# A change to a kernel

A Trainium2 kernel in raw Bass. Each change is traced through the code before it is run; then its result is given, and at the end why.

## The inputs

From the reference program:

~~~python
D_MODEL = 1024
BATCH = 1
SEQ = 128
DEPTH = 2
DEC_BATCH = 1
DEC_SEQ = 512
PAST_LEN = 128
GRID_W = 64
N_HEADS = 8
HEAD_DIM = 64
W_ATT = N_HEADS * HEAD_DIM
NA_ROWS = 8
NA_COLS = 16
NA_SPAN = 2 * NA_COLS
ROPE_BASE = 10000.0
Q_BLOCK = 128
W_CONV = 512
CONV_K = 31
W_POOL = 512
POOL_WINDOWS = (2, 4, 8, 16)
POOL_GROUP = W_POOL // len(POOL_WINDOWS)
W_SGU = 512
SGU_GROUPS = 4
SGU_GROUP_W = W_SGU // SGU_GROUPS
SGU_CHUNK = 128
N_BRANCH = 4
BRANCH_W = 512
N_EXPERTS = 16
EC_CAPACITY = 2
D_EXPERT = 1024
EPS = 1e-6
NEG_INF = -1e30
IN_SIZES = (W_ATT, W_ATT, W_ATT, 2 * W_CONV, W_POOL, W_SGU, W_SGU, N_BRANCH * D_MODEL)
D_IN = sum(IN_SIZES)
IN_SPLITS = tuple(int(s) for s in np.cumsum(IN_SIZES)[:-1])
kernel_name = "hybrid_diffusion_parallel_mixer_step"
_drawn_inputs = setup_inputs
def setup_inputs(seed: int = 0) -> dict:
    key = jax.random.key(seed)
    ks = iter(jax.random.split(key, 40))
    nrm = lambda shape, s: jax.random.normal(next(ks), shape, jnp.float32) * s
    D = D_MODEL
    return {
        'x_prompt': nrm((BATCH, SEQ, D), 1.0),
        'x_sample': nrm((DEC_BATCH, DEC_SEQ, D), 1.0),
        'cache_k': nrm((DEC_BATCH, DEPTH, N_HEADS, PAST_LEN, HEAD_DIM), 1.0),
        'cache_v': nrm((DEC_BATCH, DEPTH, N_HEADS, PAST_LEN, HEAD_DIM), 1.0),
        'c': nrm((DEC_BATCH, D), 1.0),
        'c_ctx': nrm((D,), 1.0),
        'w_ada': nrm((DEPTH, D, 6 * D), 0.5 * D ** -0.5),
        'b_ada': nrm((DEPTH, 6 * D), 0.02),
        'norm1_g': 1.0 + nrm((DEPTH, D), 0.02),
        'w_in': nrm((DEPTH, D, D_IN), D ** -0.5),
        'rpb': nrm((DEPTH, N_HEADS, 2 * NA_ROWS - 1, 2 * NA_COLS - 1), 0.1),
        'conv_w': nrm((DEPTH, CONV_K, W_CONV), CONV_K ** -0.5),
        'conv_b': nrm((DEPTH, W_CONV), 0.02),
        'conv_ln_g': 1.0 + nrm((DEPTH, W_CONV), 0.02),
        'conv_ln_b': nrm((DEPTH, W_CONV), 0.02),
        'pool_w': nrm((DEPTH, len(POOL_WINDOWS), POOL_GROUP, POOL_GROUP), POOL_GROUP ** -0.5),
        'pool_scale': 1.0 + nrm((DEPTH, W_POOL), 0.02),
        'sgu_ln_g': 1.0 + nrm((DEPTH, W_SGU), 0.02),
        'sgu_ln_b': nrm((DEPTH, W_SGU), 0.02),
        'sgu_w': nrm((DEPTH, SGU_GROUPS, SGU_CHUNK, SGU_CHUNK), SGU_CHUNK ** -0.5),
        'sgu_b': 1.0 + nrm((DEPTH, SGU_GROUPS, SGU_CHUNK), 0.02),
        'w_branch': nrm((DEPTH, N_BRANCH, BRANCH_W, D), BRANCH_W ** -0.5),
        'w_out': nrm((DEPTH, D, D), D ** -0.5),
        'norm2_g': 1.0 + nrm((DEPTH, D), 0.02),
        'w_router': nrm((DEPTH, D, N_EXPERTS), D ** -0.5),
        'w1': nrm((DEPTH, N_EXPERTS, D, D_EXPERT), D ** -0.5),
        'w3': nrm((DEPTH, N_EXPERTS, D, D_EXPERT), D ** -0.5),
        'w2': nrm((DEPTH, N_EXPERTS, D_EXPERT, D), D_EXPERT ** -0.5),
        'final_g': 1.0 + nrm((D,), 0.02),
    }
def setup_inputs(seed=0):
    import zlib
    import numpy as np
    out = dict(_drawn_inputs(seed))
    spreads = {}
    factors = {'cache_k': 3.915,
     'cache_v': 3.288,
     'norm1_g': 2.902,
     'rpb': 8.0,
     'conv_b': 7.116,
     'conv_ln_g': 8.0,
     'conv_ln_b': 21.395,
     'pool_scale': 8.0,
     'sgu_ln_g': 8.0,
     'sgu_ln_b': 8.0,
     'sgu_b': 8.0,
     'norm2_g': 6.863,
     'final_g': 7.448}
    for name, (base, spread) in spreads.items():
        noise = np.random.default_rng([zlib.crc32(name.encode()), seed]).standard_normal(out[name].shape)
        drawn = base * np.exp(spread * noise) if base else spread * noise
        out[name] = __import__('jax').numpy.asarray(drawn.astype(out[name].dtype))
    for name, factor in factors.items():
        out[name] = (out[name] * factor).astype(out[name].dtype)
    return out
~~~

## The kernel

This version passes the check below. Parts that the changes do not touch are left out, as marked.

~~~python
from contextlib import ExitStack
import numpy as np
import concourse.bass as bass
from concourse import mybir
F32 = mybir.dt.float32
U32 = mybir.dt.uint32
ALU = mybir.AluOpType
ACT = mybir.ActivationFunctionType
AX = mybir.AxisListType.X
P = 128
LAYERS = 2
D = 1024
KC = D // P
LAT, CTX = 512, 128
TOK = LAT + CTX
HALF = TOK // 2
TT = TOK // P
HEADS, HD = 8, 64
# ... lines 19 to 21 left out
BC = BW // P
# ... lines 23 to 29 left out
NE = 16
CAPL, CAPC = 2 * LAT // NE, 2 * CTX // NE
CAP = CAPL + CAPC
HALVES = 2 * NE
EPS = 1e-6
NEG = -1e30
SLOTS = 3
WIDE = 48
# ... lines 38 to 41 left out
PHASES = ("conv0", "conv1", "pool", "u", "v", "q", "k", "val")
# ... lines 43 to 47 left out
for _l in range(LAYERS):
    TILES.append([])
    for _name in PHASES:
        _n = ada_phase(_l, _name)
        TILES[_l] += [(_name, 0)] + ([("ada", _n)] if _n is not None else []) \
            + [(_name, _m) for _m in range(1, 5 if _name == "v" else 4)]
TILE_AT = [{_t: _n for _n, _t in enumerate(_tiles)} for _tiles in TILES]
MIX_ORDER = []
for _l in range(LAYERS):
    _order = [("ada", _n) for _n in range(ADA_EARLY[0])] if _l == 0 else []
    for _name in PHASES:
        _n = ada_phase(_l, _name)
        _order += [(_name, 0)] + ([("ada", _n)] if _n is not None else [])
    for _n in GATE_ORDER:
        _order += [("gate", 2 * _n), ("branch", _n), ("gate", 2 * _n + 1)]
    MIX_ORDER.append(_order + [("out", 0), ("out", 1)])
# ... lines 64 to 70 stand in the diff
    MIX_AT.append(_at)
    _at += len(MIX_ORDER[_l]) + (len(NEXT_ADA) if _l == 0 else 0)
    EXP_AT.append(_at)
    _at += EXP_BLOCKS * NE
BLOCK_AT = [{_b: MIX_AT[_l] + _n for _n, _b in enumerate(MIX_ORDER[_l])} for _l in range(LAYERS)]
for _n, _b in enumerate(NEXT_ADA):
    BLOCK_AT[1][_b] = EXP_AT[0] - len(NEXT_ADA) + _n
def tile_count(phase, m):
    return sum(name != "ada" for name, _ in TILES[0][:TILE_AT[0][phase, m] + 1])
def staged_before(l, n):
    return l * -(-(EXP_BLOCKS * NE - SLOTS - (n - SLOTS) % STAGES) // STAGES) + (n - SLOTS) // STAGES
# ... lines 82 to 86 left out
SQ_AT, ADD_AT, NORM_AT = {}, {}, {}
# ... lines 88 to 92 left out
    if _key[0] != "conv":
        NORM_AT[_key] = _norm
        _norm += 1
PER_LAYER = dict(
    x_stored=16, x_back=16, params_in=16, cache_in=32, ffn_zeroed=32, pads_zero=1,
    tile_done=33, conv_sig=8, conv_in=8, pool_in=8, u_ready=4, zv_ready=5, q_in=8, k_in=8, v_in=8,
    conv_summed=1, conv_mean=1, conv_centred=8, conv_var=1, conv_norm=6, conv_ready=4,
    pool_d=4, poolw_done=4, pool_ready=8, sgu_norm=5, sgu_mixed=4, sgu_ready=4, turned=8, roped=8,
    v_turned=5, v_tok=5, prob_pad=1, bias_built=24,
    s_done=20, s_ready=40, p_exp=40, p_norm=40, p_turned=40, pt_ready=40, o_done=20, o_ready=8,
# ... lines 103 to 109 stand in the diff
    for name, n in parts:
        out[name] = at
        at += n
    return out, at
PAR, NPAR = _layout([("b_ada", 48), ("g1", KC), ("g2", KC), ("conv_b", BC), ("conv_g", BC),
                     ("conv_beta", BC), ("pool_scale", BC), ("conv_w", BC * TAPS), ("router", KC * NE),
                     ("pool_w", BW), ("sgu_w", BW), ("sgu_g", BW), ("sgu_beta", BW), ("sgu_b", BW)])
CON, NCON = _layout([("cos", LAT), ("sin", LAT), ("ident", P), ("ones", P), ("perm", P),
                     ("mask", 3 * 32), ("edge", 4 * 2 * 8), ("final_g", KC)])
def group_major(ap):
# ... lines 120 to 122 left out
def step_kernel(nc, a):
    with ExitStack() as ctx:
        def sb(name, n):
            return ctx.enter_context(nc.sbuf_tensor(name, [P, n], F32))
        def sem(name):
            return ctx.enter_context(nc.semaphore(name))
# ... lines 129 to 132 left out
        region_b = sb("region_b", 3 * BC * TOK + BC * 656)
        region_r = sb("region_r", 7168)
# ... lines 135 to 138 left out
        rstd = sb("rstd", 656)
# ... lines 140 to 143 left out
        PS = [ctx.enter_context(nc.psum_tensor(f"ps{i}", [P, 2, 512], F32)) for i in range(4)]
# ... lines 145 to 156 left out
        br_att = region_b[:, 0:2560].rearrange("p (c t) -> p c t", c=BC)
        br_pool = region_b[:, 2560:5120].rearrange("p (c t) -> p c t", c=BC)
        br_sgu = region_b[:, 5120:7680].rearrange("p (c t) -> p c t", c=BC)
        br_conv = region_b[:, 7680:7680 + BC * 656].rearrange("p (c t) -> p c t", c=BC)
        YP = CPAD + LAT + CPAD + CTX + CPAD
        ypad = region_b[:, 0:BC * YP].rearrange("p (b t) -> p b t", b=BC)
        vT = br_att
        ada_row = region_x[:, 0:1024].rearrange("p (b n) -> p b n", b=2)
        ada_row_next = region_r[:, 6016:7040].rearrange("p (b n) -> p b n", b=2)
        mod_next = sig[:, 0:96].rearrange("p (c g) -> p c g", g=2)
        ada_part = small[:, 80:112].rearrange("p (m g c) -> p m g c", m=4, g=4)
        zp = region_r[:, 0:4 * PLEN].rearrange("p (c t) -> p c t", c=BC)
        zp_flat = region_r[:, 0:4 * PLEN]
        psum_a = region_r[:, 4 * PLEN:5 * PLEN]
        psum_b = region_r[:, 5 * PLEN:6 * PLEN]
# ... lines 172 to 174 left out
        k_rot = region_r[:, 0:2048].rearrange("p (c t) -> p c t", c=PAIRS)
        val = region_r[:, 2048:4608].rearrange("p (t c) -> p t c", t=TT)
        ck = region_r[:, 4608:5120].rearrange("p (c t) -> p c t", c=PAIRS)
        cv = region_r[:, 5120:5632]
        bias_m = region_r[:, 5632:7168].rearrange("p (b v s) -> p b v s", b=2, v=3)
        bias_w = rstd[:, 0:ROWS * WIDE].rearrange("p (r s) -> p r s", r=ROWS)
        prob = sq[:, 0:2 * 448].rearrange("p (b s) -> p b s", b=2)
        prob_t = [[sig[:, TOK + c * P:TOK + (c + 1) * P] for c in range(4)],
                  [sq[:, 896 + c * P:896 + (c + 1) * P] for c in range(3)] + [sig[:, TOK + 512:TOK + 640]]]
        gate = sig[:, 0:TOK]
        gv = region_x[:, 2560:5120].rearrange("p (t c) -> p t c", t=TT)
        mixed = region_x[:, 1920:2560]
        nmax, rsum, rinv = small[:, 0:2], small[:, 2:4], small[:, 4:6]
        stats6 = small[:, 8:38].rearrange("p (t s) -> p t s", t=TT)
        stats2 = small[:, 38:48].rearrange("p (t s) -> p t s", t=TT)
        vroot = small[:, 48:53]
        merged = region_x[:, :].rearrange("p (k t) -> p k t", k=KC)
# ... lines 192 to 197 stand in the diff
        xs = region_r[:, 0:KC * CAP].rearrange("p (k c) -> p k c", k=KC)
        HC = 4 * CAP
        sil = [region_r[:, 3200 + b * HC:3200 + (b + 1) * HC] for b in range(2)]
        xs_next = region_r[:, 3840:3840 + KC * CAP]
        act = region_r[:, 4608:4608 + KC * CAP].rearrange("p (f c) -> p f c", f=KC)
        yT = region_r[:, 5632:5632 + HC].rearrange("p (k c) -> p k c", k=4)
        logit_row = region_r[:, 2560:3200].rearrange("p (b t) -> p b t", b=2)
        affW = region_r[0:NE, 640:1280]
        best = region_r[0:NE, 1280:1280 + CAP]
        best_at = region_r[0:NE, 1408:1408 + CAP]
        aff = rstd[:, 0:80].rearrange("p (t e) -> p t e", t=TT)
# ... lines 209 to 214 stand in the diff
        stage_in = [sem(f"stage_in{i}") for i in range(STAGES)]
        start_in, cond_in, cond_ready = sem("start_in"), sem("cond_in"), sem("cond_ready")
        stored, kv_stored, bias_in = sem("stored"), sem("kv_stored"), sem("bias_in")
        rows_in, rows_added = sem("rows_in"), [sem("rows_added0"), sem("rows_added1")]
        out_ready = sem("out_ready")
        names = """x_stored x_back params_in cache_in ffn_zeroed dve_step pool_step
            squared square_used norm_sum var_ready root_ready xr_ready h_ready hc_ready ada_rows ada_row_in ada_turned ada_part_in ada_half mod_sum mod_ready
            tile_done conv_sig conv_in pool_in u_ready zv_ready q_in k_in v_in
            pads_zero conv_summed conv_mean conv_centred conv_var conv_norm conv_ready
            pool_d poolw_done pool_ready sgu_norm sgu_mixed sgu_ready turned roped
            v_turned v_tok prob_pad bias_built
            s_done s_ready p_exp p_norm p_turned pt_ready o_done o_ready
# ... lines 227 to 233 stand in the diff
        def linker(eng, own):
            n = {}
            def inc(ins, name=own, by=1):
                n[name] = n.get(name, 0) + by
                ins.then_inc(S[name], by)
                return n[name]
            def link(ins, name=own):
                eng.wait_ge(S[name], inc(ins, name))
            return link, inc
        def needs(eng, l):
            def need(name, n):
                eng.wait_ge(S[name], l * PER_LAYER[name] + n)
            return need
        @block.sync
        def _(sp):
# ... lines 249 to 255 left out
            for l in range(LAYERS):
                if l:
                    for half in range(2):
                        sp.wait_ge(S[f"ffn_in{half}"], 16 * l)
# ... lines 260 to 265 left out
                def load_stage(n):
# ... lines 267 to 269 left out
                    at = (n - SLOTS) % STAGES
                    sp.dma_start(stage[at], expert_block(n)).then_inc(stage_in[at], 16)
# ... lines 272 to 276 left out
                if l == 0:
                    for n, b in enumerate(NEXT_ADA):
# ... lines 279 to 284 left out
                for n in range(SLOTS + 3, EXP_BLOCKS * NE):
# ... lines 286 to 292 left out
        def _(pe):
# ... lines 294 to 305 left out
            def columns(split):
                return ((0, 0, HALF), (1, HALF, TOK)) if split == "half" else ((0, 0, LAT), (1, LAT, TOK))
# ... lines 308 to 311 left out
            def norm_sum(key):
                pe.wait_ge(S["square_used"], ADD_AT[key] + KC - 1)
                over_partitions(PS[2], rstd, columns("half"), S["norm_sum"])
# ... lines 315 to 317 left out
            def layer(l):
# ... lines 319 to 321 left out
                def evacuated(name, m):
# ... lines 323 to 325 left out
                    signal, each = {"pool": ("pool_in", 2), "u": ("u_ready", 1), "v": ("zv_ready", 1), "q": ("q_in", 2),
                                    "k": ("k_in", 2), "val": ("v_in", 2)}[name]
                    return signal, each * (m + 1)
# ... lines 329 to 338 left out
                def project(w, m, split):
                    ps = tile_slot()
                    for k in range(KC):
                        if tile[0] == 1:
                            h_chunk("in", l, k)
                        for b, t0, t1 in columns(split):
                            args = dict(start=k == 0, stop=k == KC - 1)
                            at = (ps[:, b, 0:t1 - t0], w[:, k, m * P:(m + 1) * P], h[:, k, t0:t1])
                            last = (pe.matmul if (k, b) == (KC - 1, 1) else mm)(*at, **args)
# ... lines 348 to 364 left out
                def ada_beside(phase, m):
                    n = ada_phase(l, phase)
                    if n is not None and m == 0:
                        ada_rows(l, n, tile_slot())
                    if n is not None and m == 1:
# ... lines 370 to 382 left out
                for phase, split in (("conv0", "group"), ("conv1", "group"), ("pool", "group"), ("u", "half")):
# ... lines 384 to 388 left out
                def conv_sum(done):
                    over_partitions(PS[3], rstd, ((0, 0, LAT), (1, CCTX, CLEN)), S[done])
# ... lines 391 to 457 left out
                def scores(u):
# ... lines 459 to 467 left out
                    if cb is None:
# ... lines 469 to 481 left out
                def turn_probs(u, hb):
# ... lines 483 to 485 left out
                    for i, (c0, _, _) in enumerate(key_chunks(units[u][1])):
                        last = pe.transpose(PS[2][:, 1, i * P:(i + 1) * P], prob[:, hb, c0:c0 + P], ident)
                    last.then_inc(S["p_turned"], 1)
                def weigh_values(u):
# ... lines 490 to 493 left out
                    if cb is None and m + 1 < PAIRS:
                        need("s_ready", 2 * u + 3)
                    chunks = key_chunks(cb)
                    for i, (_, n, src) in enumerate(chunks):
                        for hb in range(2):
                            rows, cols = slice(hb * HD, (hb + 1) * HD), slice((2 * m + hb) * HD, (2 * m + hb + 1) * HD)
                            out = PS[2][rows, 0, 384:512] if cb is None else PS[3][rows, 0, cb * P:(cb + 1) * P]
# ... lines 501 to 520 left out
                for o, n in enumerate(GATE_ORDER):
                    base = block_at["gate", 2 * n]
                    split = "group" if n == 1 else "half"
# ... lines 524 to 589 left out
                for k in range(KC):
                    h_chunk("mix", l, k)
                    at = PAR["router"] + k * NE
                    grp = slice(32 * (k % 4), 32 * (k % 4) + 32)
                    for b, t0, t1 in columns("half"):
                        last = (mm if (k, b) < (KC - 1, 1) else pe.matmul)(
                            PS[3][grp, b, 0:HALF], params[:, at:at + 32], h[:, k, t0:t1], start=k < 4, stop=k >= 4,
# ... lines 597 to 613 left out
                for t in range(TT):
                    last = pe.transpose(PS[2][0:NE, t // 4, (t % 4) * P:(t % 4 + 1) * P], aff[:, t, :], ident)
# ... lines 616 to 620 left out
                next_ada(("turn", 3))
                turn_h2(4)
                next_ada(("rows", 4), ("turn", 4), ("rows", 5), ("turn", 5))
                need("best_found", 1)
                pe.transpose(PS[3][0:CAP, 0, 0:NE], best, ident[0:NE, 0:NE])
                pe.transpose(PS[3][0:CAP, 0, NE:2 * NE], best_at, ident[0:NE, 0:NE]).then_inc(S["best_turned"], 1)
                a_ps, b_ps = PS[0][:, 0, 0:HC], PS[0][:, 1, 0:HC]
                y_ps, yt_ps = PS[1][:, 0, 0:HC], PS[3][:, 0, :]
                def turn(*args):
                    ins = pe.transpose(*args)
# ... lines 631 to 638 stand in the diff
                    last.then_inc(S["rows_turned"], 1)
                def turn_y(j):
                    need("y_copied", j + 2)
                    need("y_scaled", j + 2)
                    for k in range(4):
                        last = (pe.transpose if k == 3 else turn)(
                            yt_ps[0:CAP, k * P:(k + 1) * P], yT[:, k, :], ident)
                    last.then_inc(S["y_turned"], 1)
                def expert_block(n, turns, ps, moving, done):
                    w = weights(EXP_AT[l] + n, turns)
                    for m in range(4):
                        for k in range(KC):
                            for at in range(0, P, WCOLS):
                                z = (m, k, at) == (3, KC - 1, P - WCOLS)
                                ins = (pe.matmul if z else mm)(
                                    ps[at:at + WCOLS, m * CAP:(m + 1) * CAP],
                                    w[:, k, m * P + at:m * P + at + WCOLS], moving[:, k, :],
                                    start=k == 0, stop=k == KC - 1, tile_position=(0, at))
                    ins.then_inc(S[done], 1)
                    read(EXP_AT[l] + n)
                def expert_half(i, n, turns, second):
                    need("xs_ready", i + 1 if type(i) is not int or i else 2)
                    if type(i) is not int or i:
                        need("sil_ready", i)
# ... lines 663 to 669 stand in the diff
                    if second:
# ... lines 671 to 678 stand in the diff
                    expert_half(i, FIRST_BLOCKS, i - 2, True)
                for b in range(LAST_BLOCKS):
                    turn_y(HALVES - 3 + b)
                    need("act_ready", HALVES)
                    expert_block(FIRST_BLOCKS + LOOP_BLOCKS + b, 0, y_ps, act, "y_done")
                turn_y(HALVES - 1)
                need("xs_parked", HALVES)
                for k in range(KC):
                    if k % 4 == 0:
                        need(f"ffn_in{k // 4}", 16)
                    if k >= 2:
                        need("ffn_added", 2 * (k - 1))
                    for t in range(TT):
                        last = pe.transpose(PS[k % 2][:, t // 4, (t % 4) * P:(t % 4 + 1) * P],
                                            ffn_tok[:, t, k * P:(k + 1) * P], ident)
# ... lines 694 to 700 left out
        def _(sc):
# ... lines 702 to 706 left out
            def square(key, k, src, n):
                if k >= 3:
                    sc.wait_ge(S["square_used"], ADD_AT[key] + k - 2)
                dst = sq2[:, k % 2, 0:n] if k else rstd[:, 0:n]
# ... lines 711 to 714 left out
            def modulate(l, norm):
                at = KC * NORM_AT["mix" if norm else "in", l]
                sc.wait_ge(S["mod_ready"], 2 * l + norm + 1)
                for k in range(KC):
                    sc.wait_ge(S["xr_ready"], at + k + 1)
# ... lines 720 to 730 left out
            def layer(l):
# ... lines 732 to 735 left out
                def ada_between(phase, m):
                    n = ada_phase(l, phase)
                    if n is not None and m < 2:
# ... lines 739 to 743 left out
                if l == 0:
# ... lines 745 to 750 left out
                    root(1, rstd[:, 0:TOK])
# ... lines 752 to 760 left out
                for half in range(2):
                    sc.dma_start(a["ffn"][:, :, half * 512:(half + 1) * 512], zp_flat[:, 0:2560].rearrange("p (t d) -> p t d", t=TT))\
# ... lines 763 to 799 left out
                sc.activation(rstd[:, 0:CLEN], rstd[:, 0:CLEN], ACT.Sqrt).then_inc(S["root_ready"], 1)
# ... lines 801 to 828 left out
                def exp_scores(u, hb):
                    need("s_ready", 2 * u + hb + 1)
                    lo = 320 if units[u][1] is None else 64
# ... lines 832 to 880 left out
                root(3 * l + 3, rstd[:, 0:TOK])
# ... lines 882 to 894 left out
                sc.activation(affT[:, 0:LAT], PS[2][0:NE, 0, :], ACT.Copy).then_inc(S["aff_copied"], 1)
                sc.activation(affT[:, LAT:TOK], PS[2][0:NE, 1, 0:CTX], ACT.Copy).then_inc(S["aff_copied"], 1)
                def h_rows_out(t):
                    need("h2_turned", t + 1)
                    sc.activation(h_tok[:, t, :].rearrange("p (b d) -> p b d", b=2), PS[0][:, :, :],
                                  ACT.Copy).then_inc(S["h2_tok"], 1)
                    need("h2_tok", t + 1)
                    sc.dma_start(a["h_tok"][t * P:(t + 1) * P, :], h_tok[:, t, :]).then_inc(S["h2_stored"], 16)
# ... lines 903 to 907 left out
                    ada_rows_in(l + 1, 3, PS[1], ada_row_next)
                h_rows_out(2)
                h_rows_out(3)
                if l + 1 < LAYERS:
                    ada_parts_in(l + 1, 3, PS[1])
                h_rows_out(4)
                if l + 1 < LAYERS:
                    for n in range(4, ADA_EARLY[1]):
                        ada_rows_in(l + 1, n, PS[1], ada_row_next)
                        ada_parts_in(l + 1, n, PS[1])
                def scale_y(j):
# ... lines 919 to 925 stand in the diff
                sc.sem_inc(S["y_scaled"], 2)
                for i in range(HALVES):
                    need("a_done", i + 1)
                    if i >= 2:
                        need("act_ready", i // 2 * 2)
                    sc.activation(sil[i % 2], PS[0][:, 0, 0:HC], ACT.Silu).then_inc(S["sil_ready"], 1)
                    if i >= 3:
                        scale_y(i - 3)
                    n = (blocks_of(i)[2] or 0) + SLOTS
                    if SLOTS < n < EXP_BLOCKS * NE:
                        at, slot = (n - SLOTS) % STAGES, (EXP_AT[l] + n) % SLOTS
                        sc.wait_ge(stage_in[at], 16 * (staged_before(l, n) + 1))
                        sc.wait_ge(slot_used[slot], first_in_slot(EXP_AT[l] + n) + 1)
                        sc.activation(ring[:, slot * 4096:(slot + 1) * 4096], stage[at], ACT.Copy)\
                            .then_inc(slot_loaded[slot], 16)
# ... lines 941 to 948 stand in the diff
                    need("ffn_added", 2 * (k + 1))
                    square(("in", l + 1), k, x[:, k, :], TOK)
                root(3 * l + 4, rstd[:, 0:TOK])
            for l in range(LAYERS):
                layer(l)
        @block.vector
        def _(v):
            link, inc = linker(v, "dve_step")
            def add_square(key, k, n):
                v.wait_ge(S["squared"], SQ_AT[key] + k + 1)
                link(v.tensor_tensor(rstd[:, 0:n], rstd[:, 0:n], sq2[:, k % 2, 0:n], ALU.add), "square_used")
            def inverse_root(key, roots):
                v.wait_ge(S["norm_sum"], NORM_AT[key] + 1)
                inc(v.tensor_scalar(rstd[:, 0:TOK].rearrange("p (b t) -> p b t", b=2), PS[2][:, :, 0:HALF],
                                    1.0 / D, EPS, ALU.mult, ALU.add), "var_ready")
                v.wait_ge(S["root_ready"], roots)
                link(v.reciprocal(rstd[:, 0:TOK], rstd[:, 0:TOK]))
            def normalise(key, roots):
                inverse_root(key, roots)
                for k in range(KC):
                    v.tensor_tensor(h[:, k, :], x[:, k, :], rstd[:, 0:TOK], ALU.mult).then_inc(S["xr_ready"], 1)
            def modulation(l, norm, g, raw):
                n0, n1 = (0, 4 * ADA_EARLY[l]) if norm == 0 else (4 * ADA_EARLY[l], 48)
                v.wait_ge(S["mod_sum"], ADA_BLOCKS * l + n1 // 4)
                link(v.tensor_tensor(mod3[:, n0:n1, :], raw[:, n0:n1, :],
                                     par("b_ada", 48)[:, n0:n1].unsqueeze(2).broadcast_to([P, n1 - n0, 2]), ALU.add))
                link(v.scalar_tensor_tensor(msc[:, norm], mod3[:, 24 * norm + 8:24 * norm + 16, :], 1.0,
                                            par(g, KC).unsqueeze(2).broadcast_to([P, KC, 2]), ALU.add, ALU.mult),
                     "mod_ready")
            def layer(l):
# ... lines 979 to 997 left out
                for c in range(BC):
                    cw = par("conv_w", BC * TAPS)[:, c * TAPS:(c + 1) * TAPS]
                    yp, acc = ypad[:, c, :], br_conv[:, c, 0:CLEN]
                    link(v.tensor_scalar(acc, yp[:, 0:CLEN], cw[:, 0:1], par("conv_b", BC)[:, c:c + 1], ALU.mult, ALU.add))
                    for tap in range(1, TAPS):
                        if c < BC - 1 and tap == (TAPS - 1, TAPS // 2, TAPS // 3)[c]:
                            conv_input(c + 1)
                        link(v.scalar_tensor_tensor(acc, yp[:, tap:tap + CLEN], cw[:, tap:tap + 1], acc, ALU.mult, ALU.add))
                link(v.tensor_tensor(rstd[:, 0:CLEN], br_conv[:, 0, 0:CLEN], br_conv[:, 1, 0:CLEN], ALU.add))
                link(v.tensor_tensor(rstd[:, 0:CLEN], rstd[:, 0:CLEN], br_conv[:, 2, 0:CLEN], ALU.add))
                link(v.tensor_tensor(rstd[:, 0:CLEN], rstd[:, 0:CLEN], br_conv[:, 3, 0:CLEN], ALU.add), "conv_summed")
                need("conv_mean", 1)
                for c in range(BC):
                    for b, t0, t1 in ((0, 0, LAT), (1, CCTX, CLEN)):
                        v.scalar_tensor_tensor(br_conv[:, c, t0:t1], PS[3][:, b, 0:t1 - t0], -1.0 / BW,
                                               br_conv[:, c, t0:t1], ALU.mult, ALU.add).then_inc(S["conv_centred"], 1)
# ... lines 1014 to 1016 left out
                link(v.memset(rstd[:, LAT:CCTX], 1.0))
                for b, t0, t1 in ((0, 0, LAT), (1, CCTX, CLEN)):
                    link(v.tensor_scalar(rstd[:, t0:t1], PS[3][:, b, 0:t1 - t0], 1.0 / BW, EPS, ALU.mult, ALU.add),
                         "conv_norm")
                v.wait_ge(S["root_ready"], 4 * l + 2)
                link(v.reciprocal(rstd[:, 0:CLEN], rstd[:, 0:CLEN]))
                need("conv_centred", 2 * BC)
                for c in range(BC):
                    inc(v.tensor_tensor(br_conv[:, c, 0:CLEN], br_conv[:, c, 0:CLEN], rstd[:, 0:CLEN], ALU.mult),
# ... lines 1026 to 1030 left out
                link(v.tensor_scalar(vroot, stats2[:, :, 1], EPS, None, ALU.add), "var_ready")
                v.wait_ge(S["root_ready"], 4 * l + 3)
                link(v.reciprocal(vroot, vroot))
                for t in range(TT):
# ... lines 1035 to 1037 left out
                    link(v.tensor_tensor(gv[:, t, :], gv[:, t, :], par("sgu_beta", BW), ALU.add), "sgu_norm")
                def rope(n, src, dst, m, name):
# ... lines 1040 to 1043 left out
                    link(v.tensor_tensor(dst[:, m, :], dst[:, m, :], sig[:, 0:LAT], ALU.add), "roped")
# ... lines 1045 to 1052 left out
                def gate_tokens(g):
# ... lines 1054 to 1056 left out
                    link(v.tensor_tensor(mixed[:, 0:LAT].rearrange("p (t q) -> p t q", t=4),
                                         PS[3][:, 0, :].rearrange("p (t q) -> p t q", t=4),
                                         sb_row.unsqueeze(1).broadcast_to([P, 4, P]), ALU.add))
                    link(v.tensor_tensor(mixed[:, LAT:TOK], PS[3][:, 1, 0:CTX], sb_row, ALU.add))
# ... lines 1061 to 1063 left out
                def biased(u, hb):
# ... lines 1065 to 1069 left out
                    if cb is not None:
                        need("bias_built", 3 * (2 * m + hb + 1))
                        var = bias_m[:, hb, (0, 1, 1, 2)[cb], :]
                        link(v.tensor_tensor(pr[:, 64:320], ps[:, 0:256], var, ALU.add))
                    link(v.tensor_copy(pr[:, 320:448], ps[:, 256:384]))
                    lo = 320 if cb is None else 64
                    v.tensor_reduce(nmax[:, hb:hb + 1], pr[:, lo:448], AX, ALU.max, negate=True)\
                        .then_inc(S["s_ready"], 1)
                def normed(u, hb):
                    lo = 320 if units[u][1] is None else 64
# ... lines 1080 to 1105 left out
                for o, n in enumerate(GATE_ORDER):
                    for m in range(KC):
# ... lines 1108 to 1120 left out
                        if o:
                            link(v.tensor_tensor(merged[:, m, :], merged[:, m, :], gate, ALU.add), "br_used")
# ... lines 1123 to 1125 left out
                def add_gated(m, ps, gate):
                    for g, (b, t0, t1) in enumerate(((0, 0, LAT), (1, LAT, TOK))):
                        yield v.scalar_tensor_tensor(x[:, m, t0:t1], ps[:, b, 0:t1 - t0], mod3[:, gate + m, g:g + 1],
                                                     x[:, m, t0:t1], ALU.mult, ALU.add)
# ... lines 1130 to 1140 left out
                by_grp = PS[2][:, :, :].rearrange("p b n -> p (b n)")[:, 0:TOK]\
                    .rearrange("p (t g s) -> p t s g", t=TT, g=4)[:, :, 0:NE, :]
                link(v.tensor_reduce(aff, by_grp, AX, ALU.add))
                link(v.tensor_reduce(rt_max, aff, AX, ALU.max))
                link(v.tensor_tensor(aff, aff, rt_max.unsqueeze(2).broadcast_to([P, TT, NE]), ALU.subtract), "logit_sub")
                need("aff_exp", 1)
                link(v.tensor_reduce(rt_sum, aff, AX, ALU.add))
                link(v.reciprocal(rt_sum, rt_sum))
                link(v.tensor_tensor(aff, aff, rt_sum.unsqueeze(2).broadcast_to([P, TT, NE]), ALU.mult), "aff_ready")
                need("aff_copied", 2)
                link(v.tensor_copy(affW, affT))
                for c0, t0, t1, cap in ((0, 0, LAT, CAPL), (CAPL, LAT, TOK, CAPC)):
                    for c in range(c0, c0 + cap, 8):
                        link(v.max(best[:, c:c + 8], affW[:, t0:t1]))
                        link(v.max_index(best_raw[:, c:c + 8], best[:, c:c + 8], affW[:, t0:t1]))
                        if c + 8 < c0 + cap:
                            link(v.match_replace(affW[:, t0:t1], best[:, c:c + 8], affW[:, t0:t1], -1.0))
                link(v.tensor_copy(best_at[:, 0:CAPL], best_raw[:, 0:CAPL]))
                link(v.tensor_scalar(best_at[:, CAPL:CAP], best_raw[:, CAPL:CAP], float(LAT), None, ALU.add), "best_found")
                need("best_turned", 1)
# ... lines 1161 to 1166 stand in the diff
                    need("y_done", j + 1)
                    need("y_turned", j + 1)
                    v.tensor_copy(flat(yT), PS[1][:, 0, 0:HC]).then_inc(S["y_copied"], 1)
                def to_ring(m):
                    n = m + SLOTS
                    if n >= EXP_BLOCKS * NE:
                        return
                    at, slot = (n - SLOTS) % STAGES, (EXP_AT[l] + n) % SLOTS
                    v.wait_ge(stage_in[at], 16 * (staged_before(l, n) + 1))
                    v.wait_ge(slot_used[slot], first_in_slot(EXP_AT[l] + n) + 1)
                    v.tensor_copy(ring[:, slot * 4096:(slot + 1) * 4096], stage[at]).then_inc(slot_loaded[slot], 16)
                v.sem_inc(S["y_copied"], 1)
                for g in range(2):
                    need("rows_turned", g + 1)
                    v.tensor_copy(flat(xs)[:, g * HC:(g + 1) * HC], PS[2][:, g, 0:HC]).then_inc(S["xs_ready"], 1)
                for i in range(HALVES):
                    e, half = divmod(i, 2)
                    need("rows_turned", i + 3)
                    v.tensor_copy(xs_next[:, half * HC:(half + 1) * HC], PS[2][:, 0, 0:HC]).then_inc(S["xs_parked"], 1)
                    w1, w3, w2 = blocks_of(i)
                    to_ring(w1)
                    need("b_done", i + 1)
                    need("sil_ready", i + 1)
                    if half == 0:
                        inc(v.tensor_tensor(sil[0], PS[0][:, 1, 0:HC], sil[0], ALU.mult), "b_used")
                    elif e < NE - 1:
                        need("xs_parked", i + 1)
                        v.tensor_copy(flat(xs), xs_next).then_inc(S["xs_ready"], 2)
# ... lines 1195 to 1197 left out
                    if half:
                        link(v.tensor_tensor(flat(act)[:, HC:2 * HC], PS[0][:, 1, 0:HC], sil[1], ALU.mult), "b_used")
                        v.tensor_copy(flat(act)[:, 0:HC], sil[0]).then_inc(S["act_ready"], 2)
                for j in range(HALVES - 2, HALVES):
                    copy_y(j)
                for k in range(KC):
                    need("ffn_turned", k + 1)
                    for g, (b, t0, t1) in enumerate(((0, 0, LAT), (1, LAT, TOK))):
                        link(v.scalar_tensor_tensor(x[:, k, t0:t1], PS[k % 2][:, b, 0:t1 - t0], mod3[:, 40 + k, g:g + 1],
                                                    x[:, k, t0:t1], ALU.mult, ALU.add), "ffn_added")
# ... lines 1208 to 1219 left out
            for k in range(KC):
                v.scalar_tensor_tensor(h[:, k, :], x[:, k, :], con("final_g", KC)[:, k:k + 1], rstd[:, 0:TOK],
                                       ALU.mult, ALU.mult).then_inc(out_ready, 1)
        @block.gpsimd
        def _(g):
            g.wait_ge(start_in, 16 * 2)
            link, inc = linker(g, "pool_step")
            def ada_sum(l, n, raw):
                g.wait_ge(S["ada_part_in"], ADA_BLOCKS * l + n + 1)
                link(g.tensor_tensor(ada_part[:, :, 0:2, :], ada_part[:, :, 0:2, :], ada_part[:, :, 2:4, :], ALU.add),
                     "ada_half")
                g.tensor_tensor(raw[:, 4 * n:4 * n + 4, :], ada_part[:, :, 0, :], ada_part[:, :, 1, :],
                                ALU.add).then_inc(S["mod_sum"], 1)
            def modulate_context(l, norm):
                at = KC * NORM_AT["mix" if norm else "in", l]
                g.wait_ge(S["mod_ready"], 2 * l + norm + 1)
                for k in range(KC):
                    g.wait_ge(S["xr_ready"], at + k + 1)
                    g.tensor_scalar(h[:, k, LAT:TOK], h[:, k, LAT:TOK], msc[:, norm, k, 1:2],
                                    mod3[:, 24 * norm + k, 1:2], ALU.mult, ALU.add).then_inc(S["hc_ready"], 1)
            def layer(l):
# ... lines 1241 to 1248 stand in the diff
                first = ADA_EARLY[l] + 2
                early = sums.index(ADA_EARLY[l])
                for n in sums[:early]:
                    ada_sum(l, n, mod3)
                modulate_context(l, 0)
                for n in sums[early:sums.index(first)]:
                    ada_sum(l, n, mod3)
                for c in range(BC):
                    w = 2 << c
                    if c == 1:
# ... lines 1259 to 1262 left out
                    for d in range(c + 1):
                        dst = (psum_a, psum_b)[d % 2]
                        width -= 1 << d
                        link(g.tensor_tensor(dst[:, 0:width], src[:, 0:width], src[:, 1 << d:(1 << d) + width], ALU.add))
# ... lines 1267 to 1269 left out
                    for t0, n in ((0, LAT), (PCTX - PPAD, CTX)):
                        for e, at in enumerate((off + t0, off + t0 + n - 8)):
                            link(g.tensor_tensor(src[:, at:at + 8], src[:, at:at + 8], edge[:, e * 8:(e + 1) * 8], ALU.mult))
# ... lines 1273 to 1281 left out
                for head in range(HEADS):
# ... lines 1283 to 1288 left out
                    for var in range(3):
                        at = WIDE // 3 - 8 * var
                        g.tensor_tensor(
                            bias_m[:, head % 2, var, :].rearrange("p (g r j) -> p g r j", g=4, r=ROWS),
                            bias_w[:, :, at:at + 32].rearrange("p r (g j) -> p g r j", g=4),
                            mask[:, var, :].rearrange("p (g j) -> p g j", g=4).unsqueeze(2).broadcast_to([P, 4, ROWS, 8]),
                            ALU.add).then_inc(S["bias_built"], 1)
                if l + 1 < LAYERS:
                    ada_sum(l + 1, 0, mod_next)
                    ada_sum(l + 1, 1, mod_next)
                modulate_context(l, 1)
                if l + 1 < LAYERS:
                    for n in range(2, ADA_EARLY[l + 1]):
                        ada_sum(l + 1, n, mod_next)
# ... lines 1303 to 1327 stand in the diff
                    add_rows(j)
            for l in range(LAYERS):
                layer(l)
def span_start(cb):
    return min(max(cb * COLS - COLS // 2, 0), GRID_W - 2 * COLS)
def attention_units():
    return [(pair, cb) for pair in range(PAIRS) for cb in (0, 1, 2, 3, None)]
def key_chunks(cb):
    if cb is None:
        return [(320, P, 4)]
# ... lines 1338 to 1342 left out
def _constants():
    half, nf = HD // 2, HD // 4
# ... lines 1345 to 1349 left out
    for part, pos in ((0, tok // GRID_W), (1, tok % GRID_W)):
        ang = (pos[:, None].astype(np.float32) * inv[None, :]).astype(np.float32)
        for s in range(2):
            rows = slice(part * half + s * nf, part * half + (s + 1) * nf)
# ... lines 1354 to 1360 left out
    for var, cb in enumerate((0, 1, 3)):
# ... lines 1362 to 1385 left out
def kernel(**inputs):
# ... lines 1387 to 1392 left out
    conv = w_in[:, :, 1536:2560].reshape(L, D, 2, BC, P)[:, :, ::-1].transpose(0, 1, 3, 2, 4).reshape(L, D, 1024)
    parts = [conv, w_in[:, :, 2560:3072], w_in[:, :, 3072:3584], w_in[:, :, 3584:4096], w_in[:, :, 0:1536]]
    ada, into = _blocks(i["w_ada"]), _blocks(np.concatenate(parts, -1))
    at = {name: n for n, name in enumerate(PHASES)}
    gates = _blocks(w_in[:, :, 4096:])
    branches = [_blocks(i["w_branch"][:, n], D) for n in range(4)]
    outs = _blocks(i["w_out"])
    def weight_block(l, name, n):
        if name in at:
            return into[l, at[name]]
# ... lines 1403 to 1410 left out
    w_exp = w_exp.reshape(L, HALVES + 2, 3, P, 4096)
    w_first, w_last = w_exp[:, 0:2, 0:2].reshape(L, FIRST_BLOCKS, P, 4096), w_exp[:, HALVES:, 2]
    w_exp = w_exp[:, 2:HALVES]
    params = np.zeros((L, P, NPAR), np.float32)
    row = lambda v: np.broadcast_to(v.reshape(L, 1, -1), (L, P, v[0].size))
    for name, value in (
# ... lines 1417 to 1420 left out
            ("router", i["w_router"].reshape(L, KC, P, NE).transpose(0, 2, 1, 3).reshape(L, P, -1)),
# ... lines 1422 to 1437 left out
                                .reshape(P, -1), np.zeros((P, 30), np.float32)], 1),
        "consts": consts, "params": params, "bias": bias,
        "w_mix0": w_mix[0], "w_mix1": w_mix[1], "w_ada": w_ada, "w_exp": w_exp, "w_first": w_first, "w_last": w_last,
        "ck": i["cache_k"][0].reshape(L, PAIRS, 2, P, HD).transpose(0, 2, 4, 1, 3).reshape(L, P, PAIRS, P),
        "cv": i["cache_v"][0].transpose(0, 2, 1, 3).reshape(L, P, BW),
    }
    arrays = {k: np.ascontiguousarray(v) for k, v in arrays.items()}
    nc = bacc.Bacc("TRN2", target_bir_lowering=False, num_devices=1)
    a = {k: nc.dram_tensor(f"in_{k}", v.shape, F32, kind="ExternalInput").ap() for k, v in arrays.items()}
    a["x_store"] = nc.dram_tensor("x_store", (P, KC * TOK), F32, kind="Internal").ap()
# ... lines 1448 to 1453 stand in the diff
    step_kernel(nc, a)
    r = run(nc, [{f"in_{k}": v for k, v in arrays.items()}], core_ids=[0]).results[0]
    y = r["out_y"].transpose(1, 0, 2).reshape(D, TOK).T
    new_k = r["out_new_k"].reshape(L, 2, HD, PAIRS, CTX).transpose(0, 3, 1, 4, 2).reshape(1, L, HEADS, CTX, HD)
    new_v = r["out_new_v"].reshape(L, CTX, HEADS, HD).transpose(0, 2, 1, 3)[None]
    return (np.ascontiguousarray(y[LAT:][None]), np.ascontiguousarray(y[:LAT][None]),
            np.ascontiguousarray(new_k), np.ascontiguousarray(new_v))
~~~

## The check

Each version is built for the chip and then run in the instruction-level simulator with its race detector on. The run must end, and the outputs must be finite and agree with the reference within bounds. A version can fail by a data race, a semaphore race, a deadlock, NaN or inf, wrong values, a read of memory that it has not written, or a refusal by the build. The simulator fills memory that was never written with NaN and refuses most reads of bytes that still belong to an earlier tile.

## Change 1, to the kernel above

~~~diff
--- before.py
+++ after.py
@@ -64,7 +64,6 @@
 NEXT_ADA = [("ada", _n) for _n in range(ADA_EARLY[1])]
 EXP_BLOCKS = 6
 FIRST_BLOCKS, LOOP_BLOCKS, LAST_BLOCKS = 4, 3 * (HALVES - 2), 2
-FETCHES = HALVES + 2
 STAGES = 4
 MIX_AT, EXP_AT, _at = [], [], 0
 for _l in range(LAYERS):
@@ -103,7 +102,7 @@
     gate_done=32, gate_sig=64, br_done=32, br_used=32, out_done=8, x_mixed=16,
     logits=1, logit_rows=1, logit_turned=1, logit_sub=1, aff_exp=1, aff_ready=1, aff_turned=1, aff_copied=2,
     best_found=1, best_turned=1, slot_ready=1, h2_turned=5, h2_tok=5, h2_stored=80,
-    rows_turned=34, xs_parked=32, xs_ready=32, a_done=32, b_done=32, b_used=32, sil_ready=32, act_ready=32,
+    rows_turned=34, rows_split=32, xs_parked=32, xs_ready=32, a_done=32, b_done=32, b_used=32, sil_ready=32, act_ready=32,
     y_done=32, y_copied=33, y_turned=33, y_scaled=34, ffn_in0=16, ffn_in1=16, ffn_turned=8, ffn_added=16)
 def _layout(parts):
     at, out = 0, {}
@@ -192,6 +191,7 @@
         h_tok = region_x[:, :].rearrange("p (t d) -> p t d", t=TT)
         ffn_tok = h_tok
         xs_half = [region_b[0:CAP, b * 512:(b + 1) * 512] for b in range(2)]
+        xs_first, xs_rows = region_b[0:CAP, 0:D], region_r[0:CAP, 640:640 + D]
         y_tok = region_b[0:CAP, D:2 * D]
         affT = region_r[0:NE, 1664:2304]
         stage = [region_b[:, 2048:6144], region_b[:, 6144:10240], hT[:, 0:4096], region_x[:, 0:4096]]
@@ -209,6 +209,7 @@
         best_raw = region_r[0:NE, 1536:1536 + CAP].bitcast(U32)
         slot_gate = rstd[0:CAP, 80:80 + NE]
         slot_half = rstd[0:CAP, 112:112 + 2 * NE].bitcast(U32)
+        slot_row = rstd[0:CAP, 144:144 + NE].bitcast(U32)
         rt_max, rt_sum = small[:, 56:61], small[:, 61:66]
         slot_loaded = [sem(f"slot_loaded{i}") for i in range(SLOTS)]
         slot_used = [sem(f"slot_used{i}") for i in range(SLOTS)]
@@ -227,7 +228,7 @@
             gate_done gate_sig br_done br_used out_done x_mixed
             logits logit_rows logit_turned logit_sub aff_exp aff_ready aff_turned aff_copied
             best_found best_turned slot_ready h2_turned h2_tok h2_stored
-            rows_turned xs_parked xs_ready a_done b_done b_used sil_ready act_ready
+            rows_turned rows_split xs_parked xs_ready a_done b_done b_used sil_ready act_ready
             y_done y_copied y_turned y_scaled ffn_in0 ffn_in1 ffn_turned ffn_added""".split()
         S = {n: sem(n) for n in names}
         block = ctx.enter_context(nc.Block())
@@ -631,8 +632,11 @@
                     if pending:
                         ins.then_inc(slot_used[pending.pop(0)], 1)
                     return ins
-                def turn_rows(g, fetched, b=0):
-                    pe.wait_ge(rows_in, l * (16 * FETCHES) + fetched * 16)
+                def turn_rows(g, b=0):
+                    if type(g) is int and g < 2:
+                        pe.wait_ge(rows_in, l * (16 * NE) + 16)
+                    else:
+                        need("rows_split", g - 1)
                     for k in range(4):
                         last = (pe.transpose if k == 3 else turn)(
                             PS[2][:, b, k * CAP:(k + 1) * CAP], xs_half[b][:, k * P:(k + 1) * P], ident[0:CAP, 0:CAP])
@@ -663,7 +667,7 @@
                     expert_block(n, turns, a_ps, xs, "a_done")
                     if type(i) is not int or i:
                         need("xs_parked", i)
-                    turn_rows(i + 2, i + 3)
+                    turn_rows(i + 2)
                     if type(i) is not int or i:
                         need("b_used", i)
                     expert_block(n + 1, turns, b_ps, xs, "b_done")
@@ -671,8 +675,8 @@
                         turn_y(i - 3)
                         need("act_ready", i - 1)
                         expert_block(n + 2, turns, y_ps, act, "y_done")
-                turn_rows(0, 2, 0)
-                turn_rows(1, 2, 1)
+                turn_rows(0, 0)
+                turn_rows(1, 1)
                 expert_half(0, 0, 0, False)
                 expert_half(1, 2, 0, False)
                 with pe.Fori(2, HALVES) as i:
@@ -919,7 +923,7 @@
                     e, half = divmod(j, 2)
                     need("y_turned", j + 2)
                     if e:
-                        sc.wait_ge(rows_added[half], l * (16 * NE) + 16 * e)
+                        sc.wait_ge(rows_added[0], l * (16 * NE) + 16 * e)
                     sc.activation(y_tok[:, half * 512:(half + 1) * 512], PS[3][0:CAP, 0, :], ACT.Copy,
                                   scale=slot_gate[:, e:e + 1]).then_inc(S["y_scaled"], 1)
                 need("slot_ready", 1)
@@ -941,8 +945,8 @@
                 for j in range(HALVES - 3, HALVES):
                     scale_y(j)
                 need("h2_stored", 16 * TT)
-                for half in range(2):
-                    sc.wait_ge(rows_added[half], l * (16 * NE) + 16 * NE)
+                for half, each in enumerate((16 * NE, 16)):
+                    sc.wait_ge(rows_added[half], (l + 1) * each)
                     sc.dma_start(ffn_tok[:, :, half * 512:(half + 1) * 512], a["ffn"][:, :, half * 512:(half + 1) * 512])\
                         .then_inc(S[f"ffn_in{half}"], 16)
                 for k in range(KC):
@@ -1161,6 +1165,7 @@
                 for half in range(2):
                     link(v.tensor_scalar(slot_half.rearrange("p (e b) -> p e b", b=2)[:, :, half],
                                          PS[3][0:CAP, 0, NE:2 * NE], 2.0, float(half), ALU.mult, ALU.add))
+                link(v.tensor_copy(slot_row, PS[3][0:CAP, 0, NE:2 * NE]))
                 link(v.tensor_copy(slot_gate, PS[3][0:CAP, 0, 0:NE]), "slot_ready")
                 flat = lambda t: t.rearrange("p k c -> p (k c)")
                 def copy_y(j):
@@ -1241,8 +1246,8 @@
                 need = needs(g, l)
                 if l:
                     g.wait_ge(S["y_turned"], l * PER_LAYER["y_turned"])
-                    for half in range(2):
-                        g.wait_ge(rows_added[half], l * (16 * NE))
+                    for half, each in enumerate((16 * NE, 16)):
+                        g.wait_ge(rows_added[half], l * each)
                 link(g.memset(ypad, 0.0))
                 g.memset(zp, 0.0).then_inc(S["pads_zero"], 1)
                 sums = list(range(0 if l == 0 else ADA_EARLY[l], ADA_BLOCKS))
@@ -1303,25 +1308,39 @@
                 need("slot_ready", 1)
                 need("h2_stored", 16 * TT)
                 need("ffn_zeroed", 32)
-                def fetch_rows(n):
-                    if n >= 2:
-                        need("rows_turned", n if n > 2 else 1)
-                    at = n if n < HALVES else n - 2
-                    g.indirect_dma_start(out=xs_half[n if n < 2 else 0], out_offset=None, in_=a["h_rows"],
-                                         in_offset=bass.IndirectOffsetOnAxis(ap=slot_half[:, at:at + 1], axis=0))\
+                def fetch_rows(e):
+                    if e > 1:
+                        need("rows_split", 2 * e - 2)
+                    g.indirect_dma_start(out=xs_rows if e else xs_first, out_offset=None, in_=a["h_tok"],
+                                         in_offset=bass.IndirectOffsetOnAxis(ap=slot_row[:, e:e + 1], axis=0))\
                         .then_inc(rows_in, 16)
+                def split_rows(n):
+                    g.wait_ge(rows_in, l * (16 * NE) + 16 * (min(n, HALVES - 1) // 2 + 1))
+                    need("rows_turned", n if n > 2 else 1)
+                    g.tensor_copy(xs_half[0], xs_rows[:, n % 2 * 512:(n % 2 + 1) * 512]).then_inc(S["rows_split"], 1)
                 def add_rows(j):
-                    half = j % 2
+                    e, half = divmod(j, 2)
+                    if e < NE - 1:
+                        if half:
+                            need("y_scaled", j + 3)
+                            g.indirect_dma_start(out=a["ffn_tok"], in_=y_tok, in_offset=None, compute_op=ALU.add,
+                                                 out_offset=bass.IndirectOffsetOnAxis(ap=slot_row[:, e:e + 1], axis=0))\
+                                .then_inc(rows_added[0], 16)
+                        return
                     need("y_scaled", j + 3)
                     g.indirect_dma_start(out=a["ffn_rows"], in_=y_tok[:, half * 512:(half + 1) * 512], in_offset=None,
                                          compute_op=ALU.add,
                                          out_offset=bass.IndirectOffsetOnAxis(ap=slot_half[:, j:j + 1], axis=0))\
                         .then_inc(rows_added[half], 16)
-                for n in range(3):
-                    fetch_rows(n)
+                fetch_rows(0)
+                fetch_rows(1)
+                split_rows(2)
                 for i in range(HALVES):
-                    if i + 3 < FETCHES:
-                        fetch_rows(i + 3)
+                    n = i + 3
+                    if n < HALVES + 2:
+                        split_rows(n)
+                        if n % 2 and n // 2 + 1 < NE:
+                            fetch_rows(n // 2 + 1)
                     if i >= 3:
                         add_rows(i - 3)
                 for j in range(HALVES - 3, HALVES):
@@ -1448,6 +1467,7 @@
     a["h_rows"] = nc.dram_tensor("h_rows", (2 * TOK, D // 2), F32, kind="Internal").ap()
     a["h_tok"] = a["h_rows"].rearrange("(t b) d -> t (b d)", b=2)
     a["ffn_rows"] = nc.dram_tensor("ffn_rows", (2 * TOK, D // 2), F32, kind="Internal").ap()
+    a["ffn_tok"] = a["ffn_rows"].rearrange("(t b) d -> t (b d)", b=2)
     a["ffn"] = a["ffn_rows"].rearrange("(t p b) d -> p t (b d)", p=P, b=2)
     for name, shape in (("y", (P, KC, TOK)), ("new_k", (L, P, PAIRS, CTX)), ("new_v", (L, CTX, BW))):
         a[name] = nc.dram_tensor(f"out_{name}", shape, F32, kind="ExternalOutput").ap()
~~~

### Trace

1. Hunks in order.
- `FETCHES` is removed.
- `rows_split=32` is added to `PER_LAYER` and later to `names`.
- `xs_first` is `region_b[0:80, 0:1024]`, and `xs_rows` is `region_r[0:80, 640:1664]`.
- `slot_row` is `rstd[0:80, 144:160]` as U32.
- PE `turn_rows` waits on `rows_in` for g<2 and on `rows_split` otherwise. Its calls change to match.
- Scalar `scale_y` waits on `rows_added[0]` for both halves, and the load of `ffn` waits for 256 and 16 per layer.
- Vector writes `slot_row` from PS[3].
- GpSimd's start-of-layer waits follow the new totals.
- GpSimd `fetch_rows` fetches whole rows, `split_rows` copies half of them, and `add_rows` adds whole rows except for the last expert.
- `a["ffn_tok"]` is added as a view of `ffn_rows`.

2. Names. Are any uses of `FETCHES` left? Its three printed uses, in `turn_rows` and in the GpSimd loop, are replaced. `rows_split` stands in both lists, and `a["ffn_tok"]` is set before `step_kernel`.

3. Space of `xs_rows`. Columns 640:1664 cover `affW` (640:1280), `best` (1280:1360), `best_at` (1408:1488) and `best_raw` (1536:1616). They end where `affT` starts, and `xs` ends at 640. `logit_row`, `sil`, `xs_next`, `act` and `yT` start at 2560 or later. Can fetch 1 overwrite `best` while it is read? GpSimd waits `need("slot_ready", 1)`, which follows Vector's wait on `best_turned`, and PE raises that after both transposes. Vector's own scans are linked before `best_found`. This closes.

4. `slot_row`. It does not overlap `slot_gate` (80:96) or `slot_half` (112:144). Its copy is linked before the instruction that signals `slot_ready`. PS[3] columns NE:2*NE hold the token index as fp32, and Vector's copy to U32 is the same kind of conversion as its write to `slot_half`. The next writer of `rstd` over 144:160 is Scalar's square for the next norm, after `ffn_added`. That lies behind the full `rows_added` totals, hence after the last use of the offsets. The fetches ended before the splits whose rows PE turned.

5. Split and turn counts. `split_rows(2)` waits `rows_in` 16*(2//2+1)=32 and `rows_turned` 1, then makes `rows_split` 1. `turn_rows(2)` needs `rows_split` 1. `split_rows(3)` waits 32 and `rows_turned` 3, so PE has finished with `xs_half[0]`. Middle trip n=17: it waits 16*9=144 and `rows_turned` 17, gives `rows_split` 16, and then fetch e=9 needs `rows_split` 2*9-2=16. All readers of expert 8's rows are done. Last: n=33 waits 16*16=256, reads expert 15 again, and gives 32, which `turn_rows(33)` needs. The total of 32 equals the constant. The copy is SBUF to SBUF on partitions 0:80, legal on GpSimd, and each core copies its own partitions.

6. Whole-row adds. For e=0 the add waits `y_scaled` 1+3=4, which is the initial 2 plus two scalings. `scale_y(2)` waits `rows_added[0]` 16, so `y_tok` is not overwritten early. Middle e=7: the add at j=15 waits `y_scaled` 18, and `scale_y(16)` waits 128, the eight adds 0 to 7. For e=15, `scale_y(30)` waits 240. Then j=30 adds its half on `rows_added[0]` and j=31 on `rows_added[1]`. Totals are 15*16+16=256 and 16, which match the Scalar and GpSimd waits. Could `scale_y(31)`'s wait for 240 be met by the wrong add? The same engine already passed 240 before add j=30 could be issued, so no. Both last adds follow add 14's completion, and their rows `2t` and `2t+1` are disjoint.

7. Does delaying the add to odd j close a cycle? `scale_y(2e)` runs in Scalar's trip 2e+3 and needs the add that GpSimd issues in trip 2e+2, behind `split_rows(2e+5)` and its `rows_turned` 2e+5. PE raises that in `expert_half(2e+2)` after `a_done`, needing `sil_ready` 2e+2 and `xs_parked` 2e+2, which come from trips 2e+1. No printed edge returns to Scalar's trip 2e+3.

8. First fetches against the first turn. GpSimd issues `fetch_rows(0)` and `fetch_rows(1)` back to back. In `fetch_rows`, only `if e > 1` brings a wait. Both end in `.then_inc(rows_in, 16)`. PE, for g=0 and g=1, has `pe.wait_ge(rows_in, l * (16 * NE) + 16)`. Is 16 met only by fetch 0? In layer 0 the semaphore starts at 0, and the two fetches bring it to 32 together. The Trainium skill's page "DMA: Bandwidth & Descriptors" says a DMA's increment of 16 is made of separate +1s from engines that finish independently. It says two DMAs in flight on one semaphore can fill the count before the first has landed, and that one queue does not order completions. So 9 from fetch 0 and 7 from fetch 1 meet the wait, or all 16 from fetch 1.

9. Does another wait order them? PE has none between `best_turned` and this one that covers `xs_first`; the unprinted part of the section cannot order fetch 1 after fetch 0, since both are issued on GpSimd with no line between them. The old code waited for `fetched=2`, 32, for both first turns, so the sum was unambiguous. Its fetch 2 was held by `rows_turned` 1. The new wait is for half of what may be in flight. Layer 1 repeats it at 256+16=272, with up to 288 possible.

10. Are later fetches exposed? Fetch 2 waits `rows_split` 2, reached only after GpSimd waited `rows_in` 32, and fetch e waits likewise for 16*e. Only the first pair of each layer overlaps, and `split_rows(2)` waits for the full 32.

11. Weighing. Splits, totals, placement and whole-row adds hold. The fault is PE's wait for 16 that increments of two unordered DMAs can meet. The construct is present on every schedule; the stale read of `region_b[0:80, 0:1024]` behind it is only possible. A detector of semaphore ordering should meet it first, in layer 0 at `turn_rows(0, 0)`. The forecast is a semaphore race. The remaining doubt is whether the simulator models the fetches on one queue as ordered.

Verdict before the run: it fails with a semaphore race (chance of passing: 12 in 100).

### Result

The version failed with a semaphore race.

~~~text
SemaphoreRace: PE (I-3049) waits for semaphore $116 rows_in >= 16, which can be met by Pool (I-12618) (incremented it to 16) and also by Pool (I-12621) (incremented it to 32): on hardware the wait may pass after either.
~~~

## Trying a fix

Step 8 found it: PE (I-3049) is the wait for 16 in `turn_rows`, and Pool's I-12618 and I-12621 are `fetch_rows(0)` and `fetch_rows(1)`, reaching 16 and 32. A repair must count both fetches. Waiting for 32 does so without holding back either; other printed `rows_in` waits already count theirs.

~~~diff
--- before.py
+++ after.py
@@ -635,5 +635,5 @@
                 def turn_rows(g, b=0):
                     if type(g) is int and g < 2:
-                        pe.wait_ge(rows_in, l * (16 * NE) + 16)
+                        pe.wait_ge(rows_in, l * (16 * NE) + 32)
                     else:
                         need("rows_split", g - 1)
~~~

Per layer, 32 needs both first fetches in full. `fetch_rows(2)` follows `rows_split` 2, whose split waits for `rows_turned` 3, so its increment comes after both PE waits. Neither first fetch needs a turn, so no cycle forms. Layer 1 waits for 288 after layer 0's 256. Totals are unchanged. The remaining risk is a second fault hidden behind this one, in the whole-row adds or the reuse of `xs_rows`, where the recount finds none. Chance of passing: 88 in 100.

The patched version passed the check.

The run confirms that waiting for 32 removes the race, and the check found no second fault; the patched version was not run on a chip. The patch cures the fault, because the wait now counts both DMAs. It gives up turning expert 0's rows while `fetch_rows(1)` is still in flight. GpSimd could instead wait for the layer's first 16 on `rows_in` between the two fetches, with PE's wait left as change 1 wrote it, which would give up their overlap. So the sentence above that a repair must count both fetches is too strict: ordering the second fetch after the first has landed also removes the race.

## Why change 1 failed

The message names two DMAs that can each meet PE's wait. The Trainium skill's page "DMA: Bandwidth & Descriptors" gives the reason: each DMA posts its 16 as separate increments of 1 from engines that finish independently. Before the change, `fetched=2` made both first turns wait for 32, and fetch 2 was held by `rows_turned`.

By that page a chip would be harmed too: PE could transpose `xs_first` before all its rows have landed.

The trace in hindsight. Step 8 decided it, and step 9 found no other wait between. One side count is false: step 2 says of `FETCHES` "Its three printed uses"; there are two, in `turn_rows` and in the GpSimd loop, the third line being the definition. The conclusion there is unaffected. The recounts of steps 5, 6, 7 and 10 hold: 144 and 16 at n=17, 256 at n=33, 240 for `scale_y(30)`. The first result settles step 11's doubt: the checker does not take two fetches from Pool as ordered in completion. The patched version passed with the splits and whole-row adds as the change wrote them, which agrees with those steps. Step 9 touches left-out lines but rests on the printed issue order.

To carry over. When a consumer's wait is lowered from the sum of two in-flight DMAs on one semaphore to the first one's share, check that the second cannot be issued before that wait has passed or the first has landed in full. Either order is enough.
